# Hybrid layer: windowed attention, RWKV-style scan, merge and gated feed-forward

A Trainium2 kernel in raw Bass, and a series of changes to it. Each change is traced through the code, then its result is given.

The kernel computes one layer: normalised projections feed grouped-query attention and an RWKV-style recurrence, whose outputs are merged, projected and followed by a gated feed-forward part. Each weight tile is split into a high part by the Activation engine and a low part mostly by GpSimd, and the tensor engine adds three products per step into `dense[0]` or `dense[1]`, and in the merge also into `R[0]` or `R[1]`. Six further PSUM banks, `R[0]` to `R[5]`, hold the small products of attention and of the scan. For each of the 8 pairs the scan builds scores in the `g_bank` banks, forms a triangular inverse `Y` over five masked levels and a join, and then walks four blocks of 128 tokens with the state `S`. The five engine programs run independently, and counted semaphores such as `g_done`, `l_read`, `join_read` and `u_ready` order them.

## The inputs

The reference program's inputs, by name, type and shape:

~~~text
x: float32 [1, 512, 2048]
norm_mix: float32 [1, 2048]
norm_ffn: float32 [1, 2048]
norm_final: float32 [2048]
w_in: float32 [1, 2048, 8992]
attn_sinks: float32 [1, 16]
tshift_mix: float32 [1, 3360]
decay_up: float32 [1, 64, 1024]
decay_bias: float32 [1, 1024]
iclr_up: float32 [1, 64, 1024]
iclr_bias: float32 [1, 1024]
gate_up: float32 [1, 160, 1024]
k_k: float32 [1, 1024]
k_a: float32 [1, 1024]
r_k: float32 [1, 16, 64]
lnx_w: float32 [1, 1024]
lnx_b: float32 [1, 1024]
vres_down: float32 [0, 2048, 32]
vres_mix: float32 [0, 32]
vres_up: float32 [0, 32, 1024]
vres_bias: float32 [0, 1024]
w_branch_attn: float32 [1, 1024, 2048]
w_branch_rwkv: float32 [1, 1024, 2048]
w_out: float32 [1, 2048, 2048]
ffn_gate: float32 [1, 2048, 5632]
ffn_up: float32 [1, 2048, 5632]
ffn_down: float32 [1, 5632, 2048]
~~~

## The kernel

This version passes the check below. Parts that the changes do not touch are left out, as marked.

~~~python
import math
from contextlib import ExitStack
import numpy as np
import concourse.bass as bass
from concourse import mybir
P = 128
D_MODEL, T_SEQ = 2048, 512
KD = D_MODEL // P
HEADS, HD = 16, 64
KV_HEADS = 4
GROUP = HEADS // KV_HEADS
WIDTH = HEADS * HD
KV_WIDTH = KV_HEADS * HD
PAIRS = WIDTH // P
BLOCK = 128
OPERAND_ALIGN = 1024
NB = T_SEQ // BLOCK
CHUNK = 64
LEVELS = 5
HALF = P // 2
LAMBDA = math.exp(-0.5)
DECAY_RANK, ICLR_RANK, GATE_RANK = 64, 64, 160
FFN_HIDDEN = -(-8 * D_MODEL // (3 * 256)) * 256
GROUPS_F = 4
FG = FFN_HIDDEN // P // GROUPS_F
NORM_EPS, LNX_EPS = 1e-5, 64e-5
OUT_PARTS = (1, 1, 2, 4, 4, 4)
assert sum(OUT_PARTS) == KD
SLOT = KD * P
DSLOT = FG * P
QUARTER = SLOT // 4
STAGES = KV_HEADS // 2
ATT_TILES = 2 + GROUP
LOW0 = STAGES * ATT_TILES
N_LOW = 3
RW0 = LOW0 + N_LOW
RW_TILES = 7
MERGE0 = RW0 + PAIRS * RW_TILES
OUT0 = MERGE0 + KD
FFN0 = OUT0 + KD
FGRP = 2 * FG + KD
C_MUK, C_MUR, C_MUV, C_DB, C_IB, C_KK, C_KA, C_RK, C_LW, C_LB = range(10)
NCST = 10
UNITS = 2 * NB
ATT_FILL = ({"first": 8, "scores": 4, "probs0": 4, "probs1": 4, "out": 10},
            {"first": 8, "scores": 2, "probs0": 2, "probs1": 2, "out": 4})
FILL_TILE0 = (ATT_TILES, LOW0, RW0)
for _g in range(STAGES):
    assert (NB * (sum(ATT_FILL[_g].values()) - ATT_FILL[_g]["first"]) + ATT_FILL[_g]["first"]
            == (FILL_TILE0[_g + 1] - FILL_TILE0[_g]) * KD)
FILL = {"prep": 4, "tok": 3, "solve": 2, "level_a": 2, "level_b": 1, "join_a": 2, "join_b": 2,
# ... lines 52 to 55 left out
def index(i, per, off):
    return i * per + off, off % 2, i * (per // 2) + off // 2
def first_piece(s, q):
    return 2 * q + s + 1 if q < 2 else 5 + s
def ffn_index(g, i, off):
    off += FFN0
    return g * FGRP + i * 2 + off, off % 2, g * (FGRP // 2) + i + off // 2
class Arena:
    def __init__(self, nc, at):
        self.nc, self.at = nc, at
    def __call__(self, name, shape, dt=mybir.dt.float32):
        size = int(np.prod(shape)) * (1 if dt == mybir.dt.uint8 else 4)
        t = self.nc.alloc_sbuf_tensor_at(name, [P] + list(shape), dt, offset=self.at)
        self.at += -(-size // 32) * 32
        return t
def build_layer(nc, xT, w_slots, w_ups, w_gu, w_down, norms, pair_cst, low_mu,
                sinks, consts, scan_lq, level_masks, att_cst, out):
    f32, f32r, u8 = mybir.dt.float32, mybir.dt.float32r, mybir.dt.uint8
    ALU, ACT = mybir.AluOpType, mybir.ActivationFunctionType
    AX = mybir.AxisListType.X
    MUL, ADD, SUB = ALU.mult, ALU.add, ALU.subtract
    V, A, PE = nc.vector, nc.scalar, nc.tensor
    gates_dram = nc.dram_tensor("gates_dram", (4 * PAIRS, P, T_SEQ), f32, kind="Internal").ap()
    y_dram = nc.dram_tensor("y_dram", (2 * PAIRS, P, T_SEQ), f32, kind="Internal").ap()
    x2_dram = nc.dram_tensor("x2_dram", (KD, P, T_SEQ), f32, kind="Internal").ap()
# ... lines 81 to 94 left out
    proj = front("proj", [T_SEQ + 1])
    tmp1 = front("tmp1", [T_SEQ])
    ups = [front(f"ups{i}", [3, P]) for i in range(2)]
    start = Arena(nc, front.at)
    X = start("X", [KD, T_SEQ])
    sq = [start(f"sq{i}", [T_SEQ]) for i in range(5)]
    sqsum = start("sqsum", [T_SEQ])
    qkv = Arena(nc, front.at)
    qT = [qkv(f"qT{g}", [GROUP, T_SEQ]) for g in range(STAGES)]
    vtok = [qkv(f"vtok{g}", [NB, P]) for g in range(STAGES)]
    assert qkv.at <= start.at
    att = Arena(nc, start.at)
    kT = [att(f"kT{g}", [T_SEQ]) for g in range(STAGES)]
    vT = [att(f"vT{g}", [T_SEQ]) for g in range(STAGES)]
    pT = att("pT", [2, 2, T_SEQ])
    yatt = [att(f"yatt{g}", [GROUP, T_SEQ]) for g in range(STAGES)]
    att_const = att("att_const", [2 * BLOCK + HEADS])
    dist = att_const[:, 0:2 * BLOCK]
    slopes = att_const[:, 2 * BLOCK:2 * BLOCK + HEADS]
    sink = att("sink", [HEADS])
    rowmax, negmax, rowsum, sinkexp, rowinv = (
        [att(f"{n}{i}", [GROUP]) for i in range(4)]
        for n in ("rowmax", "negmax", "rowsum", "sinkexp", "rowinv"))
# ... lines 118 to 132 left out
        rw(n, [T_SEQ]) for n in ("kkbuf", "kap", "tmp2", "gbuf", "bonus"))
    scratch_end = rw.at
    zq = rw("zq", [NB, 2, P])
    lq = rw("lq", [2, NB, 3, P])
    Lt = rw("Lt", [2, NB, P])
    Ln = rw("Ln", [2, NB, CHUNK])
    Y = rw("Y", [2, NB, P])
    masks_f32 = Y[:].rearrange("p e t n -> p (e t n)")[:, 0:P + LEVELS * HALF]
    Xc = Lt[:, 0]
    join_x = Lt[0:CHUNK, 0].rearrange("p t n -> p (t n)")
    join_w = Lt[0:CHUNK, 1].rearrange("p t n -> p (t n)")
    W1 = rw("W1", [NB, HALF])
    Lcross = rw("Lcross", [2, NB, CHUNK])
    btok, ktok, vtk = (rw(n, [NB, P]) for n in ("btok", "ktok", "vtk"))
    lv, rhs, utok = (rw(n, [NB, P]) for n in ("lv", "rhs", "utok"))
    S, SA = rw("S", [P]), rw("SA", [P])
    gout = [rw(f"gout{i}", [T_SEQ]) for i in range(2)]
    back = Arena(nc, keep.at)
    M_hi, M_lo = back("M_hi", [KD, T_SEQ], f32r), back("M_lo", [KD, T_SEQ], f32r)
    late = Arena(nc, back.at)
# ... lines 153 to 171 left out
    with ExitStack() as ctx:
        def sem(name):
            return ctx.enter_context(nc.semaphore(name))
        dense = [ctx.enter_context(nc.psum_tensor(f"dense{i}", [P, T_SEQ], f32)) for i in range(2)]
        R = [ctx.enter_context(nc.psum_tensor(f"work{i}", [P, T_SEQ], f32)) for i in range(6)]
        RX, RW, RP = (R[3], R[2]), R[4], (R[5], R[0])
        RL = (R[2], R[0])
# ... lines 179 to 242 left out
        def first_key(b):
            return 0 if b else BLOCK
        def g_bank(w):
            return ((R[3], R[4]), (R[5], R[0]))[w % 2][w // 2 % 2]
        def by_block(ap):
            return ap.rearrange("p (t n) -> p t n", t=NB)
        def of_head(bank, e):
            return bank[0:CHUNK, e * NB * CHUNK:(e + 1) * NB * CHUNK].rearrange(
                "p (t n) -> p t n", t=NB)
        def R_half(bank):
            return bank[:, 0:NB * HALF].rearrange("p (t n) -> p t n", t=NB)
        def second_halves(ap, level):
            dims = "p t" if len(ap.shape) == 3 else "p"
            split = ap.rearrange(f"{dims} (g two n) -> {dims} g two n", two=2, n=2 << level)
            return split[:, :, :, 1, :] if len(ap.shape) == 3 else split[:, :, 1, :]
        def wide(ap, n):
            return ap.unsqueeze(1).to_broadcast([P, n, ap.shape[-1]])
        def tile_of(buf, m):
            return buf[:, m, :] if isinstance(m, int) else buf[:, bass.ds(m, 1), :].rearrange(
                "p a n -> p (a n)")
        class Fill:
            def __init__(self, step, counts=FILL):
                self.pos, self.step, self.counts = 0, step, counts
            def __call__(self, place):
                for _ in range(self.counts[place]):
                    self.step(self.pos // KD, self.pos % KD)
                    self.pos += 1
        block = ctx.enter_context(nc.Block())
        @block.sync
        def _(sp):
            def load(ix, src=None, cols=SLOT):
                n, s, _ = ix
                src = w_slots[n] if src is None else src
                if not (isinstance(n, int) and n < 2):
                    sp.wait_ge(lo_ready, n - 1)
                sp.dma_start(raw[s][:, 0:cols], src).then_inc(raw_loaded[s], 16)
            sp.dma_start(norm_g[:], norms).then_inc(norms_loaded, 16)
            half = SLOT // 2
            for g in range(KD // 2):
                sp.dma_start(X[:, 2 * g:2 * g + 2, :],
                             xT[2 * g:2 * g + 2].rearrange("k p t -> p k t")).then_inc(x_loaded[g], 16)
                if g < 2:
                    sp.dma_start(raw[g][:, 0:half], w_slots[g][:, 0:half]).then_inc(first_raw[g], 16)
                if g in (3, 5):
                    s = (g - 3) // 2
                    sp.dma_start(raw[s][:, half:SLOT], w_slots[s][:, half:SLOT]).then_inc(raw_loaded[s], 16)
            sp.dma_start(cst[:], consts).then_inc(cst_loaded, 16)
            load(index(0, 2, 2))
# ... lines 291 to 293 left out
            for n in range(3, RW0 + 2):
                load(index(0, 2, n))
            sp.wait_ge(pv_read, STAGES * NB)
            sp.wait_ge(yatt_stored, 16 * STAGES)
            sp.dma_start(scanlq[:], scan_lq).then_inc(rw_loaded, 16)
            sp.dma_start(masks_f32, level_masks).then_inc(rw_loaded, 16)
# ... lines 300 to 342 left out
            def load_down(g):
                with sp.Fori(0, KD // 2) as i:
                    for u in range(2):
                        load(ffn_index(g, i, 2 * FG + u), w_down[g * KD + i * 2 + u], DSLOT)
# ... lines 347 to 366 left out
                sp.dma_start(out[m:m + count].rearrange("k p t -> p k t"), resid[:, m:m + count, :]
                             ).then_inc(out_stored, 16)
                m += count
            sp.wait_ge(out_stored, 16 * len(OUT_PARTS))
        @block.gpsimd
        def _(pool):
            def low_part(ix, cols=SLOT):
                n, s, _ = ix
                pool.wait_ge(hi_ready, n + 1)
                nc.gpsimd.tensor_tensor(wlo[s][:, 0:cols], raw[s][:, 0:cols],
                                        whi[s][:, 0:cols].bitcast(f32), SUB).then_inc(lo_ready, 1)
            pool.wait_ge(lo_ready, 3)
            with pool.Fori(1, MERGE0 // 2) as i:
                for u in range(2):
                    low_part(index(i, 2, 1 + u))
            assert MERGE0 % 2
            low_part(index(0, 2, MERGE0))
            low_part(index(0, 2, MERGE0 + 1))
            for k in range(PAIRS):
                pool.wait_ge(yb_hi, k + 1)
# ... lines 387 to 399 left out
        def _(act):
# ... lines 401 to 404 left out
            for s in range(2):
                act.sem_inc(gate_stored[s], 16)
                act.sem_inc(x2_stored[s], 16)
            def copy(dst, src, scale=1.0):
                return A.activation(dst, src, ACT.Copy, scale=scale)
            def split(ix, cols=SLOT):
                n, s, h = ix
                act.wait_ge(raw_loaded[s], h * 16 + 16)
                if not (isinstance(n, int) and n < 2):
                    act.wait_ge(tile_done, n - 1)
                copy(whi[s][:, 0:cols], raw[s][:, 0:cols]).then_inc(hi_ready, 1)
            act.wait_ge(warm, 1)
            copy(tmp1[:, 0:1], proj[:, 0:1])
            act.wait_ge(norms_loaded, 16)
            def hi_part(k):
                act.wait_ge(x_loaded[k // 2], 16)
                copy(H_hi[:, k, :], X[:, k, :], norm_g[:, 0, k:k + 1]).then_inc(h_hi_ready, 1)
            def square(k):
                if k >= 5:
                    act.wait_ge(sq_used, k - 4)
                A.activation(sq[k % 5][:], X[:, k, :], ACT.Square).then_inc(sq_ready, 1)
            def first_split(s, q):
                if q % 2 == 0:
                    act.wait_ge((first_raw, raw_loaded)[q // 2][s], 16)
                at = slice(q * QUARTER, (q + 1) * QUARTER)
                copy(whi[s][:, at], raw[s][:, at]).then_inc(first_hi if q < 3 else hi_ready, 1)
            for q in range(4):
                first_split(0, q)
# ... lines 433 to 441 left out
            act.wait_ge(tile_done, 1)
            copy(kT[0][:], dense[0][:]).then_inc(evacuated, 1)
            for k in range(6, KD):
                square(k)
            split(index(0, 2, 3))
            act.wait_ge(tile_done, 2)
            copy(vT[0][:], dense[1][:]).then_inc(evacuated, 1)
            act.wait_ge(ms_ready, 1)
            A.activation(rstd1[:], rstd1[:], ACT.Sqrt).then_inc(rms_ready, 1)
            for n in range(2, ATT_TILES):
                split(index(0, 2, n + 2))
            for g in range(STAGES):
                def next_tile(tile, k):
                    if k == KD - 1:
                        split(index(0, 2, FILL_TILE0[g] + tile + 2))
                fill = Fill(next_tile, ATT_FILL[g])
                def exps(d, e):
                    W = 2 * (g * NB + d) + e
                    act.wait_ge(stats_ready, W + 1)
                    for h in range(GROUP):
                        p_h = probs[W % 4][:, h, first_key(d):2 * BLOCK]
                        A.activation(p_h, p_h, ACT.Exp,
                                     bias=negmax[W % 4][:, h:h + 1],
                                     accum_out=rowsum[W % 4][:, h:h + 1])
                    A.activation(sinkexp[W % 4][:], sinkexp[W % 4][:], ACT.Exp).then_inc(exp_done, 1)
                def turned(d, e):
                    act.wait_ge(pt_done, 2 * (g * NB + d) + e + 5)
                    if d:
                        copy(pT[:, e, 0, :], R[5][:])
                    copy(pT[:, e, 1, :], R[0][:]).then_inc(pt_read, 1)
                act.wait_ge(vt_done, g + 1)
                copy(vtok[g][:], by_block(R[0][:])).then_inc(vtok_ready, 1)
                for e in range(2):
                    exps(0, e)
                fill("first")
                for d in range(NB):
                    D = g * NB + d
# ... lines 479 to 498 left out
            for i in range(PAIRS // 2):
                for u in range(2):
                    p = i * 2 + u
                    c = cp[u]
                    def front_tile(j):
                        split(index(i, 2 * RW_TILES, RW0 + u * RW_TILES + j + 2))
# ... lines 505 to 521 left out
                    A.activation(icl[:], R[1][:], ACT.Sigmoid, bias=c[:, C_IB:C_IB + 1]
                                 ).then_inc(up_read, 1)
                    copy(gbuf[:], R[2][:]).then_inc(up_read, 1)
                    act.wait_ge(cum_ready, p + 1)
                    A.activation(a_in[:], csum[:], ACT.Exp, scale=-LAMBDA)
# ... lines 527 to 534 left out
                    for bank, dst, count in ((R[1], btok, 1), (R[2], ktok, 2), (R[0], vtk, 3)):
                        act.wait_ge(tok_done, p * 3 + count)
                        copy(dst[:], by_block(bank[:])).then_inc(tok_read, 1)
                    fill("tok")
                    for w in range(2 * NB):
                        act.wait_ge(g_read, p * (2 * NB) + w + 1)
                        copy(Lt[:, w % 2, w // 2, :], g_bank(w)[:, 0:P]).then_inc(l_read, 1)
                    fill("solve")
                    for e in range(2):
# ... lines 544 to 548 left out
                    act.wait_ge(lv_done, p + 1)
                    copy(lv[:], by_block(R[1][:])).then_inc(lv_read, 1)
                    for level in range(LEVELS):
                        act.wait_ge(w1_done, p * LEVELS + level + 1)
                        copy(W1[:], R_half(RW)).then_inc(w1_read, 1)
                        act.wait_ge(x_done, p * LEVELS + level + 1)
                        for e in range(2):
                            done = copy(Xc[heads[e], :, heads[0]], of_head(RX[0], e))
                        done.then_inc(x_read, 1)
                        fill("level_a")
                        fill("level_b")
                    act.wait_ge(join_w_done, p + 1)
                    copy(join_w, R[4][0:CHUNK, :]).then_inc(join_w_read, 1)
                    act.wait_ge(join_x_done, p + 1)
                    copy(join_x, R[3][0:CHUNK, :]).then_inc(join_x_read, 1)
                    fill("join_a")
                    fill("join_b")
                    for t in range(NB):
                        if t + 1 < NB:
                            act.wait_ge(s_ready, p * NB + t + 1)
                            copy(SA[:], S[:], carry[:, t:t + 1]).then_inc(sa_ready, 1)
                        act.wait_ge(m2_done, p * NB + t + 1)
                        copy(utok[:, t, :], R[3][:, 0:P]).then_inc(u_ready, 1)
                        if t:
                            fill("u")
# ... lines 574 to 577 left out
                    act.wait_ge(y_done, p + 1)
                    copy(csum[:], R[5][:]).then_inc(y_ready, 1)
                    fill("y")
                    act.wait_ge(cen_done, p + 1)
# ... lines 582 to 587 left out
            for k in range(KD - 1):
                act.wait_ge(ystage_loaded[k // 2], 16)
                copy(H_hi[:, k, :], ystage[:, k, :]).then_inc(yb_hi, 1)
            act.wait_ge(y_fin, PAIRS)
            copy(H_hi[:, KD - 1, :], bonus[:]).then_inc(yb_hi, 1)
            with act.Fori(0, KD // 2) as i:
                for u in range(2):
                    m = i * 2 + u
                    split(index(i, 2, MERGE0 + u + 2))
                    act.wait_ge(mrg_ready, m + 1)
                    copy(tile_of(M_hi, m), mrg[u][:]).then_inc(m_hi_ready, 1)
            with act.Fori(0, KD // 2) as i:
                for u in range(2):
# ... lines 601 to 605 left out
                    A.activation(sqx[:], x2[u][:], ACT.Square).then_inc(x2sq_ready, 1)
                    copy(tile_of(H_hi, m), x2[u][:], norm_g[:, 1, bass.ds(m, 1)]).then_inc(x2_hi, 1)
            act.wait_ge(ms2_ready, 1)
            A.activation(rstd[:], rstd[:], ACT.Sqrt).then_inc(rms2_ready, 1)
            def hidden(g, t, cols):
                for u in range(2):
                    if u == 1:
                        hn = g * FG + t
                        act.wait_ge(gate_n_ready, hn + 1)
                        A.activation(gate_s[:], gate_n[:], ACT.Silu).then_inc(silu_ready, 1)
                    split(ffn_index(g, t, u + 2), cols)
                    if u == 1:
                        act.wait_ge(hid_ready, hn + 1)
                        copy(tile_of(G_hi, t), hid[:]).then_inc(g_hi_ready, 1)
            def last_square(m):
                act.wait_ge(fin_ready, m + 1)
                act.wait_ge(acc_ready, m + KD + 1)
                A.activation(fsq[:], tile_of(resid, m), ACT.Square).then_inc(fsq_ready, 1)
            def hidden_tiles(g):
                with act.Fori(0, FG - 1) as t:
                    hidden(g, t, SLOT)
                hidden(g, FG - 1, DSLOT)
# ... lines 628 to 644 left out
        def _(dve):
# ... lines 646 to 648 left out
            def fence():
                V.drain()
# ... lines 651 to 653 left out
            def first_low(s, q):
                if q < 3:
                    dve.wait_ge(first_hi, first_piece(s, q))
                else:
                    dve.wait_ge(hi_ready, s + 1)
                at = slice(q * QUARTER, (q + 1) * QUARTER)
                V.tensor_tensor(wlo[s][:, at], raw[s][:, at], whi[s][:, at].bitcast(f32), SUB
                                ).then_inc(first_lo if q < 3 else lo_ready, 1)
            def add_square(k):
                dve.wait_ge(sq_ready, k + 1)
                fence()
                V.tensor_tensor(sqsum[:], sqsum[:], sq[k % 5][:], ADD).then_inc(sq_used, 1)
# ... lines 666 to 689 left out
            def evacuate(dst, n, s):
                dve.wait_ge(tile_done, n + 1)
                V.tensor_tensor(dst, rstd1[:], dense[s][:], MUL).then_inc(evacuated, 1)
            def evacuate_qkv(g, j):
                n = g * ATT_TILES + j
                if j == 0:
                    evacuate(kT[g][:], n, n % 2)
                elif j == 1:
                    evacuate(vT[g][:], n, n % 2)
                else:
                    dve.wait_ge(tile_done, n + 1)
                    V.scalar_tensor_tensor(qT[g][:, j - 2, :], dense[n % 2][:], HD ** -0.5, rstd1[:],
                                           MUL, MUL).then_inc(evacuated, 1)
            def shift(dst, mu, scratch=tmp1):
                fence()
                cur, prev = proj[:, 1:T_SEQ + 1], proj[:, 0:T_SEQ]
                V.tensor_tensor(scratch[:], prev, cur, SUB)
                fence()
                V.scalar_tensor_tensor(dst, scratch[:], mu, cur, MUL, ADD).then_inc(shifted, 1)
# ... lines 709 to 711 left out
            for g in range(STAGES):
                def next_tile(tile, k):
                    if k < KD - 1:
                        return
                    if g + 1 < STAGES:
                        evacuate_qkv(g + 1, tile)
                    else:
                        evacuate(proj[:, 1:T_SEQ + 1], LOW0 + tile, tile % 2)
                        shift(low[tile][:], lowmu[:, tile:tile + 1])
                fill = Fill(next_tile, ATT_FILL[g])
                def stats(d, e):
                    D = g * NB + d
                    W = 2 * D + e
# ... lines 725 to 743 left out
                def normalise(d, e):
                    W = 2 * (g * NB + d) + e
# ... lines 746 to 776 left out
            for i in range(PAIRS // 2):
                for u in range(2):
# ... lines 779 to 783 left out
                    def gate_step(tile, k):
                        if k < KD - 1:
                            return
                        dve.wait_ge(gate_stored[tile % 2], (p * 2 + tile // 2) * 16 + 16)
                        evacuate(gout[tile % 2][:], n0 + 3 + tile, (s0 + 3 + tile) % 2)
# ... lines 789 to 807 left out
                    V.tensor_tensor(carry[:, 0:NB - 1].unsqueeze(2),
                                    by_block(csum[:])[:, 0:NB - 1, P - 1:P],
                                    middle[:, 1:NB].unsqueeze(2), ADD)
                    V.tensor_tensor(zn, by_block(csum[:]), by_block(grow[:]), SUB).then_inc(cum_ready, 1)
                    V.tensor_scalar(tmp2[:], icl[:], 1.0, col(C_KA), SUB, MUL)
                    fence()
# ... lines 814 to 831 left out
                    fence()
                    V.tensor_tensor(icl[:], tmp1[:], grow[:], MUL).then_inc(prep_ready, 1)
                    evacuate(proj[:, 1:T_SEQ + 1], n0 + 2, s0)
                    shift(vbuf[:], col(C_MUV))
# ... lines 836 to 842 left out
                    for t in range(NB):
                        for e in range(2):
                            bank = g_bank(2 * t + e)
                            dve.wait_ge(g_done, p * (2 * NB) + 2 * t + e + 1)
                            dve.sem_inc(g_seen, 1)
                            V.copy_predicated(lq[:, e, t].rearrange("p a b -> p (a b)"), lq_keep[:],
# ... lines 849 to 852 left out
                    for level in range(LEVELS):
                        dve.wait_ge(x_done, p * LEVELS + level + 1)
                        for e in range(2):
                            done = V.tensor_copy(Xc[heads[e], :, heads[1]], of_head(RX[1], e))
                        done.then_inc(xb_read, 1)
                        fill("level_a")
                        for e in range(2):
                            dve.wait_ge(p2_done, p * (2 * LEVELS) + 2 * level + e + 1)
                            dve.sem_inc(p2_seen, 1)
                            mask = masks[:, P + level * HALF:P + (level + 1) * HALF]
                            V.copy_predicated(
                                second_halves(Y[:, e], level),
                                wide(mask, NB).rearrange("p t (g n) -> p t g n", n=2 << level),
                                R_half(RP[e]).rearrange("p t (g n) -> p t g n", n=2 << level)
                            ).then_inc(p2_read, 1)
                        fill("level_b")
                    V.memset(S[:], 0.0).then_inc(s_ready, 1)
                    fill("join_a")
                    dve.wait_ge(join_done, p + 1)
                    V.tensor_copy(Y[heads[0]].rearrange("p e t n -> p (e t) n")[:, :, heads[1]],
                                  R[5][heads[0], :].rearrange("p (g n) -> p g n", n=CHUNK)
                                  ).then_inc(join_read, 1)
                    fill("join_b")
                    for t in range(NB):
                        dve.wait_ge(m1_done, p * NB + t + 1)
                        if t == 0:
                            dve.wait_ge(lv_read, p + 1)
                        V.tensor_tensor(rhs[:, t, :], lv[:, t, :], R[2][:, 0:P], ADD
                                        ).then_inc(rhs_ready, 1)
                        if t:
                            fill("u")
# ... lines 884 to 907 left out
            for k in range(PAIRS, KD):
                dve.wait_ge(yb_hi, k + 1)
                V.tensor_tensor(H_lo[:, k, :], ystage[:, k, :] if k < KD - 1 else bonus[:],
                                H_hi[:, k, :].bitcast(f32), SUB).then_inc(rwkv_lo, 1)
            with dve.Fori(0, KD // 2) as i:
                for u in range(2):
# ... lines 914 to 926 left out
            with dve.Fori(0, KD // 2) as i:
                for u in range(2):
# ... lines 929 to 932 left out
                    dve.wait_ge(tile_done, m + OUT0 + 1)
                    V.tensor_tensor(x2[u][:], xin[u][:], bank[:], ADD).then_inc(bank_read, 1)
                    V.drain().then_inc(x2_ready, 1)
                    dve.wait_ge(x2sq_ready, m + 1)
# ... lines 937 to 961 left out
            def down_tile(g, i, u):
                n, s, _ = ffn_index(g, i, 2 * FG + u)
                m = i * 2 + u
                dve.wait_ge(tile_done, n + 1)
                V.tensor_tensor(tile_of(resid, m), tile_of(resid, m), dense[s][:], ADD
                                ).then_inc(bank_read, 1)
# ... lines 968 to 976 left out
            def last_down(i, u, add=True):
                down_tile(GROUPS_F - 1, i, u)
                V.drain().then_inc(fin_ready, 1)
                if add:
                    dve.wait_ge(fsq_ready, i * 2 + u + 1)
                    V.tensor_tensor(facc[:], facc[:], fsq[:], ADD).then_inc(acc_ready, 1)
# ... lines 983 to 996 left out
        def _(pe):
            pe.sem_inc(pt_done, 4)
            pe.sem_inc(ups_done, 2)
            def steps(s, bank, ks, first, last, hi=H_hi, lo=H_lo, w0=0):
                for k in ks:
                    wk = slice((k - w0) * P, (k - w0 + 1) * P)
                    PE.matmul(bank[:], whi[s][:, wk], hi[:, k, :], start=(k == first), stop=False)
                    PE.matmul(bank[:], whi[s][:, wk], lo[:, k, :], start=False, stop=False)
                    done = PE.matmul(bank[:], wlo[s][:, wk], hi[:, k, :], start=False, stop=(k == last))
                return done
            def front_tile(ix):
                n, s, _ = ix
                pe.wait_ge(lo_ready, n + 1)
                pe.wait_ge(evacuated, n + 1)
                steps(s, dense[s], range(KD), 0, KD - 1).then_inc(tile_done, 1)
# ... lines 1012 to 1034 left out
            for g in range(STAGES):
                def next_tile(tile, k):
                    n, s, _ = index(0, 2, FILL_TILE0[g] + tile)
                    if k == 0:
                        pe.wait_ge(lo_ready, n + 1)
                        pe.wait_ge(evacuated, n + 1)
                    done = steps(s, dense[s], [k], 0, KD - 1)
                    if k == KD - 1:
                        done.then_inc(tile_done, 1)
# ... lines 1044 to 1056 left out
                def turn(d, e):
                    W = 2 * (g * NB + d) + e
# ... lines 1059 to 1074 left out
                for d in range(NB):
                    D = g * NB + d
# ... lines 1077 to 1095 left out
            for i in range(PAIRS // 2):
                for u in range(2):
                    p = i * 2 + u
                    def tile_ix(j):
                        return index(i, 2 * RW_TILES, RW0 + u * RW_TILES + j)
                    def gate_step(tile, k):
                        n, s, _ = tile_ix(3 + tile)
                        if k == 0:
                            pe.wait_ge(lo_ready, n + 1)
                            pe.wait_ge(evacuated, n + 1)
                        done = steps(s, dense[s], [k], 0, KD - 1)
                        if k == KD - 1:
                            done.then_inc(tile_done, 1)
                    fill = Fill(gate_step)
                    front_tile(tile_ix(0))
                    pe.wait_ge(low_ready, 1)
                    pe.wait_ge(pv_read, STAGES * NB)
                    pe.wait_ge(ups_loaded[u], i * 16 + 16)
                    pe.wait_ge(cen_read, p + 1)
# ... lines 1115 to 1123 left out
                    pe.wait_ge(ksq_ready, p + 1)
                    PE.matmul(R[3][:], head_ones, tmp1[:], start=True, stop=True).then_inc(kn_done, 1)
                    front_tile(tile_ix(2))
                    fill("prep")
                    pe.wait_ge(prep_ready, p + 1)
                    PE.matmul(R[3][:], head_ones, tmp2[:], start=True, stop=True).then_inc(bonus_done, 1)
                    for bank, src in ((R[1], icl), (R[2], kap), (R[0], vbuf)):
                        if src is vbuf:
                            pe.wait_ge(shifted, p * 3 + N_LOW + 3)
                        for t in range(NB):
                            done = PE.transpose(bank[:, t * P:(t + 1) * P], src[:, t * P:(t + 1) * P],
                                                ident)
                        done.then_inc(tok_done, 1)
                    fill("tok")
                    pe.wait_ge(bonus_read, p + 1)
                    pe.wait_ge(tok_read, p * 3 + 3)
                    for t in range(NB):
                        for e in range(2):
                            w = 2 * t + e
                            bank = g_bank(w)
                            if w >= 4:
                                pe.wait_ge(l_read, p * (2 * NB) + w - 3)
                            tok = slice(t * P, (t + 1) * P)
                            both = zq[heads[e], t].rearrange("p a n -> p (a n)")
                            PE.matmul(bank[:, 0:2 * P], icl[heads[e], tok], both, start=True, stop=True)
                            PE.matmul(bank[:, 2 * P:4 * P], kap[heads[e], tok], both,
                                      start=True, stop=True).then_inc(g_done, 1)
                    fill("solve")
                    pe.wait_ge(g_read, (p + 1) * (2 * NB))
                    pe.wait_ge(l_read, (p + 1) * (2 * NB))
                    for e in range(2):
                        for t in range(NB):
                            done = PE.transpose(RL[e][:, t * P:(t + 1) * P], Lt[:, e, t, :], ident)
                        done.then_inc(ln_done, 1)
                    for t in range(NB):
                        for e in range(2):
# ... lines 1160 to 1164 left out
                    for level in range(LEVELS):
                        if level:
                            pe.wait_ge(p2_read, p * (2 * LEVELS) + 2 * level)
                        for t in range(NB):
                            for e in range(2):
# ... lines 1170 to 1178 left out
                                    done = PE.transpose(RX[c][0:CHUNK, at:at + CHUNK],
                                                        Y[rows, e, t, rows], ident[rows, rows])
                        done.then_inc(x_done, 1)
                        fill("level_a")
                        pe.wait_ge(x_read, p * LEVELS + level + 1)
                        pe.wait_ge(xb_read, p * LEVELS + level + 1)
                        pe.wait_ge(w1_read, p * LEVELS + level + 1)
                        for t in range(NB):
                            for e in range(2):
                                if level < LEVELS - 1 or e + t == 0:
                                    done = PE.matmul(RP[e][:, t * HALF:(t + 1) * HALF],
                                                     Xc[heads[e], t, :], W1[heads[e], t, :],
                                                     start=True, stop=True)
                                else:
                                    for lo in (0, CHUNK):
                                        mid, c0 = lo + CHUNK // 2, t * HALF + lo // 2
                                        done = PE.matmul(RP[e][lo:mid, c0:c0 + CHUNK // 2],
                                                         Xc[heads[e], t, lo:mid],
                                                         W1[heads[e], t, lo // 2:mid - lo // 2],
                                                         start=True, stop=True)
                                if t == NB - 1:
                                    done.then_inc(p2_done, 1)
                        fill("level_b")
                    pe.wait_ge(p2_read, (p + 1) * (2 * LEVELS))
                    pe.sem_inc(join_seen, 1)
                    first, second = heads
                    for e in range(2):
                        for t in range(NB):
                            at = slice((e * NB + t) * CHUNK, (e * NB + t + 1) * CHUNK)
                            done = PE.matmul(R[4][first, at], Lcross[second, e, t, :],
                                             Y[second, e, t, second], start=True, stop=True)
                    done.then_inc(join_w_done, 1)
                    for e in range(2):
                        for t in range(NB):
                            at = slice((e * NB + t) * CHUNK, (e * NB + t + 1) * CHUNK)
                            done = PE.transpose(R[3][first, at], Y[first, e, t, first],
                                                ident[first, first])
                    done.then_inc(join_x_done, 1)
                    fill("join_a")
                    pe.wait_ge(join_w_read, p + 1)
                    pe.wait_ge(join_x_read, p + 1)
                    pe.sem_inc(join_seen, 1)
                    for g in range(2 * NB):
                        at = slice(g * CHUNK, (g + 1) * CHUNK)
                        done = PE.matmul(R[5][first, at], join_x[:, at], join_w[:, at],
                                         start=True, stop=True)
                    done.then_inc(join_done, 1)
                    fill("join_b")
                    pe.wait_ge(join_read, p + 1)
                    for t in range(NB):
                        pe.wait_ge(s_ready, p * NB + t + 1)
                        PE.matmul(R[2][:, 0:P], zq[:, t, 0, :], S[:], start=True, stop=True
                                  ).then_inc(m1_done, 1)
                        PE.matmul(R[5][:, t * P:(t + 1) * P], S[:], zq[:, t, 1, :],
                                  start=True, stop=False, skip_group_check=True)
                        fill("rhs")
                        pe.wait_ge(rhs_ready, p * NB + t + 1)
                        for e in range(2):
                            done = PE.matmul(R[3][:, heads[e]], Y[:, e, t, :], rhs[:, t, heads[e]],
                                             start=True, stop=True)
                        done.then_inc(m2_done, 1)
                        fill("u")
                        pe.wait_ge(u_ready, p * NB + t + 1)
                        if t + 1 < NB:
                            PE.matmul(R[4][:, 0:P], btok[:, t, :], utok[:, t, :],
                                      start=True, stop=False)
                            PE.matmul(R[4][:, 0:P], ktok[:, t, :], vtk[:, t, :],
                                      start=False, stop=True).then_inc(m3_done, 1)
                        for e in range(2):
                            PE.matmul(R[5][heads[e], t * P:(t + 1) * P], utok[:, t, heads[e]],
                                      lq[:, e, t, 0, :], start=False, stop=False,
                                      skip_group_check=True)
                        for e in range(2):
                            done = PE.matmul(R[5][heads[e], t * P:(t + 1) * P], vtk[:, t, heads[e]],
                                             lq[:, e, t, 2, :], start=False, stop=True,
                                             skip_group_check=True)
                        if t + 1 == NB:
                            done.then_inc(y_done, 1)
                        fill("state")
                    fill("y")
                    pe.wait_ge(y_ready, p + 1)
                    PE.matmul(R[0][:], head_center, csum[:], start=True, stop=True).then_inc(cen_done, 1)
                    fill("center")
                    pe.wait_ge(cen_read, p + 2)
                    PE.matmul(R[1][:], head_mean, tmp1[:], start=True, stop=True).then_inc(var_done, 1)
            pe.wait_ge(evacuated, MERGE0 + 2)
            pe.wait_ge(cen_read, PAIRS + 1)
            pe.wait_ge(var_read, PAIRS + 1)
            halves = ((dense[1], dense[0]), (R[0], R[1]))
            for s in range(2):
                pe.wait_ge(lo_ready, MERGE0 + s + 1)
            def merge_steps(u, half, ks):
                lo_done, flag = ((attn_lo, attn_half), (rwkv_lo, tile_done))[half]
                for k in ks:
                    pe.wait_ge(lo_done, k + 1)
                    done = steps((MERGE0 + u) % 2, halves[u][half], [half * PAIRS + k],
                                 half * PAIRS, half * PAIRS + PAIRS - 1)
                    if k == PAIRS - 1:
                        done.then_inc(flag, 1)
# ... lines 1278 to 1282 left out
            with pe.Fori(1, KD // 2) as i:
                for u in range(2):
                    n, s, _ = index(i, 2, MERGE0 + u)
                    pe.wait_ge(lo_ready, n + 1)
                    pe.wait_ge(merge_read, n - MERGE0 - 1)
                    for half, flag in ((0, attn_half), (1, tile_done)):
                        ks = range(half * PAIRS, (half + 1) * PAIRS)
                        steps(s, halves[u][half], ks, ks[0], ks[-1]).then_inc(flag, 1)
            def later_tile(ix, ks=KD, hi=H_hi, lo=H_lo):
                n, s, _ = ix
                pe.wait_ge(lo_ready, n + 1)
                pe.wait_ge(bank_read, n - OUT0 + 1)
                steps(s, dense[s], range(ks), 0, ks - 1, hi, lo).then_inc(tile_done, 1)
            def tile_as_ready(ix, ready, count, depth=KD, hi=H_hi, lo=H_lo):
                n, s, _ = ix
                pe.wait_ge(lo_ready, n + 1)
                pe.wait_ge(bank_read, n - OUT0 + 1)
                pe.wait_ge(ready, count - 1)
                steps(s, dense[s], range(depth - 1), 0, depth - 1, hi, lo)
                pe.wait_ge(ready, count)
                steps(s, dense[s], [depth - 1], 0, depth - 1, hi, lo).then_inc(tile_done, 1)
            tile_as_ready(index(0, 2, OUT0), m_lo_ready, KD, KD, M_hi, M_lo)
            later_tile(index(0, 2, OUT0 + 1), KD, M_hi, M_lo)
# ... lines 1306 to 1308 left out
            def down_tiles(g):
                tile_as_ready(ffn_index(g, 0, 2 * FG), g_lo_ready, g * FG + FG, FG, G_hi, G_lo)
                later_tile(ffn_index(g, 0, 2 * FG + 1), FG, G_hi, G_lo)
                with pe.Fori(1, KD // 2) as i:
                    for u in range(2):
                        later_tile(ffn_index(g, i, 2 * FG + u), FG, G_hi, G_lo)
            tile_as_ready(ffn_index(0, 0, 0), x2_lo, KD)
            PE.matmul(R[2][:], ones, sqacc[:], start=True, stop=True).then_inc(ss2_done, 1)
            later_tile(ffn_index(0, 0, 1))
            with pe.Fori(1, FG) as t:
# ... lines 1319 to 1328 left out
            pe.wait_ge(fsq_ready, KD)
            PE.matmul(R[2][:], ones, fsq[:], start=False, stop=True).then_inc(ss2_done, 1)
def _tiles(w):
    k, n = w.shape
    return np.ascontiguousarray(w.reshape(k // P, P, n // P, P).transpose(2, 1, 0, 3)).reshape(n // P, P, k)
# ... lines 1334 to 1357 left out
def kernel(**inputs):
# ... lines 1359 to 1407 left out
    args = {n: nc.dram_tensor(n, v.shape, mybir.dt.from_np(v.dtype), kind="ExternalInput").ap()
            for n, v in arrays.items()}
    out = nc.dram_tensor("out", (KD, P, T_SEQ), mybir.dt.float32, kind="ExternalOutput").ap()
# ... lines 1411 to 1414 left out
~~~

## The check

Each version is built for the chip and then run in the instruction-level simulator with its race detector on. The run must end, and the outputs must be finite and agree with the reference within bounds. A version can fail by a data race (a PSUM bank conflict among them), a semaphore race, a deadlock, NaN or inf, wrong values, a read of memory that it has not written, or a refusal by the build. The simulator fills memory that was never written with NaN and refuses most reads of bytes that still belong to an earlier tile.

## Change 1, to the kernel above

~~~diff
--- before.py
+++ after.py
@@ -1138,16 +1138,17 @@
                     pe.wait_ge(bonus_read, p + 1)
                     pe.wait_ge(tok_read, p * 3 + 3)
                     for t in range(NB):
-                        for e in range(2):
-                            w = 2 * t + e
-                            bank = g_bank(w)
-                            if w >= 4:
-                                pe.wait_ge(l_read, p * (2 * NB) + w - 3)
-                            tok = slice(t * P, (t + 1) * P)
-                            both = zq[heads[e], t].rearrange("p a n -> p (a n)")
-                            PE.matmul(bank[:, 0:2 * P], icl[heads[e], tok], both, start=True, stop=True)
-                            PE.matmul(bank[:, 2 * P:4 * P], kap[heads[e], tok], both,
-                                      start=True, stop=True).then_inc(g_done, 1)
+                        tok = slice(t * P, (t + 1) * P)
+                        if t >= 2:
+                            pe.wait_ge(l_read, p * (2 * NB) + 2 * t - 2)
+                        for src, half in ((icl, 0), (kap, 2 * P)):
+                            for e in range(2):
+                                done = PE.matmul(g_bank(2 * t + e)[:, half:half + 2 * P],
+                                                 src[heads[e], tok],
+                                                 zq[heads[e], t].rearrange("p a n -> p (a n)"),
+                                                 start=True, stop=True)
+                                if src is kap:
+                                    done.then_inc(g_done, 1)
                     fill("solve")
                     pe.wait_ge(g_read, (p + 1) * (2 * NB))
                     pe.wait_ge(l_read, (p + 1) * (2 * NB))
~~~

The change issues the icl products of both heads, then the kap products of both, for each block `t`, and replaces the per-head `l_read` waits with one per block. Two things are to be checked: whether the single `l_read` wait covers both `g_bank` banks reused from block `t - 2`, and whether each `g_done` count still means that both halves of that head's bank are written.

`g_bank(w)` selects by `w % 2` and `w // 2 % 2`. With `w = 2 * t + e`, head 0 alternates `R[3]` and `R[4]`, and head 1 alternates `R[5]` and `R[0]`, so block `t` reuses the banks of items 2t-4 and 2t-3. The Activation loop adds one to `l_read` per item, in order, each time behind `act.wait_ge(g_read, p * (2 * NB) + w + 1)`. The new wait asks for `p * 8 + 2t - 2`, which means items 0 to 2t-3: items 0 and 1 at t = 2, items 0 to 3 at t = 3. Both reused banks are released before the first `icl` product.

Each `g_done` increment sits on a head's `kap` matmul, and the issue order is icl 0, icl 1, kap 0, kap 1. The Trainium skill's TensorE page states that matmuls complete in program order, so count 2t+1 implies columns 0-255 and 256-511 of head 0's bank, and 2t+2 those of head 1's. The `start=True` of `kap` clears written bits, not the `icl` data. While head 0's bank is read, the tensor engine writes other banks: head 1's, then block t + 1's pair; block t + 2 waits for `l_read`.

Verdict: it passes the check.

Result: the version passed the check.

## Change 2, on top of change 1

~~~diff
--- before.py
+++ after.py
@@ -29,6 +29,7 @@
 SLOT = KD * P
 DSLOT = FG * P
 QUARTER = SLOT // 4
+LOW_PIECES = 4
 STAGES = KV_HEADS // 2
 ATT_TILES = 2 + GROUP
 LOW0 = STAGES * ATT_TILES
@@ -139,8 +140,7 @@
     Y = rw("Y", [2, NB, P])
     masks_f32 = Y[:].rearrange("p e t n -> p (e t n)")[:, 0:P + LEVELS * HALF]
     Xc = Lt[:, 0]
-    join_x = Lt[0:CHUNK, 0].rearrange("p t n -> p (t n)")
-    join_w = Lt[0:CHUNK, 1].rearrange("p t n -> p (t n)")
+    join_x, join_w = (Lt[:, i].rearrange("p t n -> p (t n)")[:, 0:NB * CHUNK] for i in range(2))
     W1 = rw("W1", [NB, HALF])
     Lcross = rw("Lcross", [2, NB, CHUNK])
     btok, ktok, vtk = (rw(n, [NB, P]) for n in ("btok", "ktok", "vtk"))
@@ -373,8 +373,12 @@
             def low_part(ix, cols=SLOT):
                 n, s, _ = ix
                 pool.wait_ge(hi_ready, n + 1)
-                nc.gpsimd.tensor_tensor(wlo[s][:, 0:cols], raw[s][:, 0:cols],
-                                        whi[s][:, 0:cols].bitcast(f32), SUB).then_inc(lo_ready, 1)
+                piece = cols // LOW_PIECES
+                for i in range(LOW_PIECES):
+                    at = slice(i * piece, (i + 1) * piece)
+                    done = nc.gpsimd.tensor_tensor(wlo[s][:, at], raw[s][:, at],
+                                                   whi[s][:, at].bitcast(f32), SUB)
+                done.then_inc(lo_ready, 1)
             pool.wait_ge(lo_ready, 3)
             with pool.Fori(1, MERGE0 // 2) as i:
                 for u in range(2):
@@ -558,9 +562,11 @@
                         fill("level_a")
                         fill("level_b")
                     act.wait_ge(join_w_done, p + 1)
-                    copy(join_w, R[4][0:CHUNK, :]).then_inc(join_w_read, 1)
+                    copy(join_w, R[4][:, 0:NB * CHUNK]).then_inc(join_w_read, 1)
                     act.wait_ge(join_x_done, p + 1)
-                    copy(join_x, R[3][0:CHUNK, :]).then_inc(join_x_read, 1)
+                    for e in range(2):
+                        done = copy(join_x[heads[e]], R[3][0:CHUNK, e * NB * CHUNK:(e + 1) * NB * CHUNK])
+                    done.then_inc(join_x_read, 1)
                     fill("join_a")
                     fill("join_b")
                     for t in range(NB):
@@ -869,9 +875,9 @@
                     V.memset(S[:], 0.0).then_inc(s_ready, 1)
                     fill("join_a")
                     dve.wait_ge(join_done, p + 1)
-                    V.tensor_copy(Y[heads[0]].rearrange("p e t n -> p (e t) n")[:, :, heads[1]],
-                                  R[5][heads[0], :].rearrange("p (g n) -> p g n", n=CHUNK)
-                                  ).then_inc(join_read, 1)
+                    for e in range(2):
+                        done = V.tensor_copy(Y[heads[0], e, :, heads[1]], R_half(RP[e])[heads[0]])
+                    done.then_inc(join_read, 1)
                     fill("join_b")
                     for t in range(NB):
                         dve.wait_ge(m1_done, p * NB + t + 1)
@@ -1186,27 +1192,22 @@
                         pe.wait_ge(w1_read, p * LEVELS + level + 1)
                         for t in range(NB):
                             for e in range(2):
-                                if level < LEVELS - 1 or e + t == 0:
-                                    done = PE.matmul(RP[e][:, t * HALF:(t + 1) * HALF],
-                                                     Xc[heads[e], t, :], W1[heads[e], t, :],
+                                for c in range(2):
+                                    first_col = t * HALF + c * (HALF // 2)
+                                    done = PE.matmul(RP[e][heads[c], first_col:first_col + HALF // 2],
+                                                     Xc[heads[e], t, heads[c]],
+                                                     W1[heads[e], t, c * (HALF // 2):(c + 1) * (HALF // 2)],
                                                      start=True, stop=True)
-                                else:
-                                    for lo in (0, CHUNK):
-                                        mid, c0 = lo + CHUNK // 2, t * HALF + lo // 2
-                                        done = PE.matmul(RP[e][lo:mid, c0:c0 + CHUNK // 2],
-                                                         Xc[heads[e], t, lo:mid],
-                                                         W1[heads[e], t, lo // 2:mid - lo // 2],
-                                                         start=True, stop=True)
                                 if t == NB - 1:
                                     done.then_inc(p2_done, 1)
                         fill("level_b")
                     pe.wait_ge(p2_read, (p + 1) * (2 * LEVELS))
                     pe.sem_inc(join_seen, 1)
                     first, second = heads
-                    for e in range(2):
-                        for t in range(NB):
-                            at = slice((e * NB + t) * CHUNK, (e * NB + t + 1) * CHUNK)
-                            done = PE.matmul(R[4][first, at], Lcross[second, e, t, :],
+                    for t in range(NB):
+                        at = slice(t * CHUNK, (t + 1) * CHUNK)
+                        for e in range(2):
+                            done = PE.matmul(R[4][heads[e], at], Lcross[second, e, t, :],
                                              Y[second, e, t, second], start=True, stop=True)
                     done.then_inc(join_w_done, 1)
                     for e in range(2):
@@ -1219,10 +1220,11 @@
                     pe.wait_ge(join_w_read, p + 1)
                     pe.wait_ge(join_x_read, p + 1)
                     pe.sem_inc(join_seen, 1)
-                    for g in range(2 * NB):
-                        at = slice(g * CHUNK, (g + 1) * CHUNK)
-                        done = PE.matmul(R[5][first, at], join_x[:, at], join_w[:, at],
-                                         start=True, stop=True)
+                    for t in range(NB):
+                        at = slice(t * CHUNK, (t + 1) * CHUNK)
+                        for e in range(2):
+                            done = PE.matmul(RP[e][first, at], join_x[heads[e], at],
+                                             join_w[heads[e], at], start=True, stop=True)
                     done.then_inc(join_done, 1)
                     fill("join_b")
                     pe.wait_ge(join_read, p + 1)
@@ -1231,7 +1233,7 @@
                         PE.matmul(R[2][:, 0:P], zq[:, t, 0, :], S[:], start=True, stop=True
                                   ).then_inc(m1_done, 1)
                         PE.matmul(R[5][:, t * P:(t + 1) * P], S[:], zq[:, t, 1, :],
-                                  start=True, stop=False, skip_group_check=True)
+                                  start=(t == 0), stop=False, skip_group_check=True)
                         fill("rhs")
                         pe.wait_ge(rhs_ready, p * NB + t + 1)
                         for e in range(2):
~~~

The change splits `low_part` into pieces, computes the products of every level per 64-row chunk and the join products per head, and sets `start` on the `S` matmuls into `R[5]` only at `t == 0`. Two things are to be checked: whether the written bits of every later column block of `R[5]` are clear when its `S` matmul arrives, and whether the narrower `RP[e]` products cover every element that the masks let `copy_predicated` take.

At t = 0 the `S` matmul writes `R[5][:, 0:128]` with `start=True` on 128 partitions. The Trainium skill's PSUM page says this clears the bits of the whole 2 KiB bank on every quadrant written, join leftovers included, and sets only the written columns. Block t's head products touch only block t's columns; other products go to `R[2]`, `R[3]`, `R[4]` or `dense`. Columns 128-511 are thus clear when their `S` matmul comes, and it overwrites.

`second_halves` pairs halves of `2 << level`, at most 32, so a pair stays inside one 64-chunk, and columns 32c to 32c+31 of each `HALF` belong to chunk c. The new products write `heads[c]` against exactly those. The skipped elements would multiply one chunk's `Xc` by the other's `W1`; the join fills Y's upper cross block.

The join is consistent: `join_x[heads[e]]` and `join_w[heads[e]]` meet in `RP[e]` columns 0-255, which `R_half(RP[e])` reads. Pieces of 512 or 352 columns tile `SLOT` and `DSLOT`, and each Q7 core runs in order, so the last piece's increment covers all four.

Verdict: it passes the check.

Result: the version passed the check.

## Change 3, to the kernel above

~~~diff
--- before.py
+++ after.py
@@ -869,9 +869,9 @@
                     V.memset(S[:], 0.0).then_inc(s_ready, 1)
                     fill("join_a")
                     dve.wait_ge(join_done, p + 1)
-                    V.tensor_copy(Y[heads[0]].rearrange("p e t n -> p (e t) n")[:, :, heads[1]],
-                                  R[5][heads[0], :].rearrange("p (g n) -> p g n", n=CHUNK)
-                                  ).then_inc(join_read, 1)
+                    for e in range(2):
+                        done = V.tensor_copy(Y[heads[0], e, :, heads[1]], R_half(RP[e])[heads[0]])
+                    done.then_inc(join_read, 1)
                     fill("join_b")
                     for t in range(NB):
                         dve.wait_ge(m1_done, p * NB + t + 1)
~~~

The change replaces the single vector copy of the join result out of `R[5]` with one copy per head out of `RP[e]`. Two things are to be checked: whether the join matmuls counted by `join_done` leave each head's product in the bank and columns that `R_half(RP[e])` reads, and whether `join_read` holds back every later write of both banks until both copies end.

The join matmuls run `for g in range(2 * NB)` and all eight write `R[5][first, at]` with `at` starting at `g * CHUNK`. With g = e * 4 + t, head 0 fills columns 0-255 of `R[5]` and head 1 fills columns 256-511. `RP` is `(R[5], R[0])`, and `R_half` takes columns 0-255. The copy for e = 0 is right. The copy for e = 1 reads `R[0]`, where no join product lands: it holds level products, the last level's on 32 rows by 32 columns of each block and earlier ones around them, including elements the masks were there to drop. Head 1's real join result is never copied.

`join_read` rises on the second copy, behind the first on the in-order vector queue, and the tensor engine waits for it before the `S` matmuls, so that place holds.

The foreign block in `Y[heads[0], 1, :, heads[1]]` enters the `R[3]` product, hence `utok`, then `S` for the next block, then `R[5]` and `csum`. The error grows from block to block, and `PE.matmul(R[0][:], head_center, csum[:]` carries it into `R[0]`, whose use gives non-finite values.

Verdict: it produces NaN or inf.

Result: the version produced NaN or inf.

~~~text
NonfiniteError: dt.float32@work0_set:[[512, 128], [1, 512]]_acted has 3328 nonfinite elements, 5.078125%
~~~

## Change 4, on top of change 2

~~~diff
--- before.py
+++ after.py
@@ -1241,21 +1241,29 @@
                                              start=True, stop=True)
                         done.then_inc(m2_done, 1)
                         fill("u")
+                        if t + 1 == NB:
+                            for tt in range(NB):
+                                cols = slice(tt * P, (tt + 1) * P)
+                                for e in range(2):
+                                    PE.matmul(R[5][heads[e], cols], vtk[:, tt, heads[e]],
+                                              lq[:, e, tt, 2, :], start=False, stop=False,
+                                              skip_group_check=True)
+                                if tt < t:
+                                    for e in range(2):
+                                        PE.matmul(R[5][heads[e], cols], utok[:, tt, heads[e]],
+                                                  lq[:, e, tt, 0, :], start=False, stop=True,
+                                                  skip_group_check=True)
                         pe.wait_ge(u_ready, p * NB + t + 1)
                         if t + 1 < NB:
                             PE.matmul(R[4][:, 0:P], btok[:, t, :], utok[:, t, :],
                                       start=True, stop=False)
                             PE.matmul(R[4][:, 0:P], ktok[:, t, :], vtk[:, t, :],
                                       start=False, stop=True).then_inc(m3_done, 1)
-                        for e in range(2):
-                            PE.matmul(R[5][heads[e], t * P:(t + 1) * P], utok[:, t, heads[e]],
-                                      lq[:, e, t, 0, :], start=False, stop=False,
-                                      skip_group_check=True)
-                        for e in range(2):
-                            done = PE.matmul(R[5][heads[e], t * P:(t + 1) * P], vtk[:, t, heads[e]],
-                                             lq[:, e, t, 2, :], start=False, stop=True,
-                                             skip_group_check=True)
                         if t + 1 == NB:
+                            for e in range(2):
+                                done = PE.matmul(R[5][heads[e], t * P:(t + 1) * P], utok[:, t, heads[e]],
+                                                 lq[:, e, t, 0, :], start=False, stop=True,
+                                                 skip_group_check=True)
                             done.then_inc(y_done, 1)
                         fill("state")
                     fill("y")
~~~

The change moves the `vtk` and `utok` products into `R[5]` from each block's iteration to the last one, issuing most of them before its `u_ready` wait. Two things are to be checked: whether the `S` product of every block of `R[5]` still has its written bits set when the deferred matmuls add to it, and whether the `u_ready` waits already passed cover each `utok[:, tt]` read early.

The `S` matmul of t = 0 alone has `start=True`: it clears the whole bank's written bits on all four quadrants and sets columns 0-127. Those of t = 1, 2 and 3 have `start=False`, find their own 128 columns clear, overwrite them and set their bits. Everything issued between goes to `R[2]`, `R[3]`, `R[4]` or, through `fill`, to `dense`, so no later clear touches `R[5]`. The deferred matmuls follow the t = 3 `S` matmul in program order, when all 512 columns are set. Each therefore adds, and every block receives its `S`, `vtk` and `utok` terms once.

The Activation engine raises `u_ready` once per `copy(utok[:, t, :], R[3][:, 0:P])`. The wait still stands in every iteration, so at t = 3 the tensor engine has already passed `p * NB + 3`, which covers `utok` blocks 0, 1 and 2. The guard `if tt < t` admits just those three. Block 3 is read after the wait for `p * NB + 4`. `vtk` was complete at `tok_read`, and `y_done` sits on the last matmul into `R[5]`, which completes after the others.

Verdict: it passes the check.

Result: the version passed the check.

## Change 5, to the kernel above

~~~diff
--- before.py
+++ after.py
@@ -101,11 +101,11 @@
     sqsum = start("sqsum", [T_SEQ])
     qkv = Arena(nc, front.at)
     qT = [qkv(f"qT{g}", [GROUP, T_SEQ]) for g in range(STAGES)]
+    kT = [qkv(f"kT{g}", [T_SEQ]) for g in range(STAGES)]
+    vT = [qkv(f"vT{g}", [T_SEQ]) for g in range(STAGES)]
     vtok = [qkv(f"vtok{g}", [NB, P]) for g in range(STAGES)]
     assert qkv.at <= start.at
     att = Arena(nc, start.at)
-    kT = [att(f"kT{g}", [T_SEQ]) for g in range(STAGES)]
-    vT = [att(f"vT{g}", [T_SEQ]) for g in range(STAGES)]
     pT = att("pT", [2, 2, T_SEQ])
     yatt = [att(f"yatt{g}", [GROUP, T_SEQ]) for g in range(STAGES)]
     att_const = att("att_const", [2 * BLOCK + HEADS])
~~~

The change allocates `kT` and `vT` from the `qkv` arena, over the bytes of `X`, instead of from `att`, which moves `vtok` and the remaining `att` buffers. Two things are to be checked: whether every read of the part of `X` beneath `kT[0]` and `vT[0]` is finished before each is written, and whether the moved `vtok` and `att` buffers overlap nothing still in use.

`X` and the `qkv` arena both begin at `front.at`. One `[T_SEQ]` row takes 2048 bytes per partition, so `qT0` and `qT1`, of four rows each, end at offset 16384. `kT[0]` then occupies 16384 to 18431, which is exactly `X[:, 8, :]`, and `vT[0]` falls on `X[:, 10, :]`.

The Activation program issues `copy(kT[0][:], dense[0][:])` after `act.wait_ge(tile_done, 1)`, and only then runs `for k in range(6, KD): square(k)`. The square of k = 8, into `sq[3]`, reads `X[:, 8, :]` after the copy has been issued over it. Its only wait is `act.wait_ge(sq_used, 4)`, which says nothing about the copy, so the read races with that write. Even in strict order it would square a projection in place of the input and spoil `sqsum`, so a chip is harmed too.

The other place is not what decides: `vtok` moves to offsets 24576 to 28671, inside `X`, and its write follows all sixteen squares in the program. `att` still starts at `start.at`, beyond `sqsum`.

Verdict: it fails with a data race.

Result: the version failed with a data race.

~~~text
RaceCondition: Single-core race (core 0)
READ(X_68) without proper synchronization with prior op WRITE(kT0_77) which is Activation instruction #33, but this READ is only synchronized with Activation instructions through #29.
Prior Instruction I-825 : ACT Activation wait:S[tile_done]>=1 out=[dt.float32@kT0_77_set:[[512, 128], [1, 512]]] in=[dt.float32@dense0_set:[[512, 128], [1, 512]], 0, 1, 0] func=ActivationFunctionType.Copy  update:S[evacuated]++1
Current Instruction I-831 : ACT Activation wait:S[sq_used]>=4 out=[dt.float32@sq3_72_set:[[512, 128], [1, 512]]] in=[dt.float32@X_68_set+4096:[[8192, 128], [1, 512]], 0, 1, 0] func=ActivationFunctionType.Square  update:S[sq_ready]++1
~~~

## Change 6, on top of change 2

~~~diff
--- before.py
+++ after.py
@@ -875,9 +875,9 @@
                     V.memset(S[:], 0.0).then_inc(s_ready, 1)
                     fill("join_a")
                     dve.wait_ge(join_done, p + 1)
-                    for e in range(2):
-                        done = V.tensor_copy(Y[heads[0], e, :, heads[1]], R_half(RP[e])[heads[0]])
-                    done.then_inc(join_read, 1)
+                    V.tensor_copy(Y[heads[0]].rearrange("p e t n -> p (e t) n")[:, :, heads[1]],
+                                  R[5][heads[0], :].rearrange("p (g n) -> p g n", n=CHUNK)
+                                  ).then_inc(join_read, 1)
                     fill("join_b")
                     for t in range(NB):
                         dve.wait_ge(m1_done, p * NB + t + 1)
@@ -1241,21 +1241,29 @@
                                              start=True, stop=True)
                         done.then_inc(m2_done, 1)
                         fill("u")
+                        if t + 1 == NB:
+                            for tt in range(NB):
+                                cols = slice(tt * P, (tt + 1) * P)
+                                for e in range(2):
+                                    PE.matmul(R[5][heads[e], cols], vtk[:, tt, heads[e]],
+                                              lq[:, e, tt, 2, :], start=False, stop=False,
+                                              skip_group_check=True)
+                                if tt < t:
+                                    for e in range(2):
+                                        PE.matmul(R[5][heads[e], cols], utok[:, tt, heads[e]],
+                                                  lq[:, e, tt, 0, :], start=False, stop=True,
+                                                  skip_group_check=True)
                         pe.wait_ge(u_ready, p * NB + t + 1)
                         if t + 1 < NB:
                             PE.matmul(R[4][:, 0:P], btok[:, t, :], utok[:, t, :],
                                       start=True, stop=False)
                             PE.matmul(R[4][:, 0:P], ktok[:, t, :], vtk[:, t, :],
                                       start=False, stop=True).then_inc(m3_done, 1)
-                        for e in range(2):
-                            PE.matmul(R[5][heads[e], t * P:(t + 1) * P], utok[:, t, heads[e]],
-                                      lq[:, e, t, 0, :], start=False, stop=False,
-                                      skip_group_check=True)
-                        for e in range(2):
-                            done = PE.matmul(R[5][heads[e], t * P:(t + 1) * P], vtk[:, t, heads[e]],
-                                             lq[:, e, t, 2, :], start=False, stop=True,
-                                             skip_group_check=True)
                         if t + 1 == NB:
+                            for e in range(2):
+                                done = PE.matmul(R[5][heads[e], t * P:(t + 1) * P], utok[:, t, heads[e]],
+                                                 lq[:, e, t, 0, :], start=False, stop=True,
+                                                 skip_group_check=True)
                             done.then_inc(y_done, 1)
                         fill("state")
                     fill("y")
~~~

The change restores the single vector copy of the join result from `R[5]` and defers the `vtk` and `utok` products into `R[5]` to the last block. Two things are to be checked: whether all columns of `R[5]` that the copy reads hold both heads' join products at `join_done`, and whether each block's `S` product keeps its written bits until the deferred matmuls add to it.

In the version it starts from, the join writes `RP[e][first, at]` with `at` inside columns 0-255, and `RP` is `(R[5], R[0])`. Head 0's four products fill `R[5]` columns 0-255; head 1's fill `R[0]` columns 0-255. The restored copy reads all 512 columns of `R[5][heads[0], :]` as eight groups of 64 and spreads them over (e, t). Groups 0-3 are head 0's results. Groups 4-7, columns 256-511, are not join products at all: the last printed writer there is the `kap` product of t = 2 and e = 1, raw unmasked scores. `join_done` is counted correctly, but head 1's result stays behind in `R[0]`.

The deferred products are in order. `start=(t == 0)` leaves every `S` block's bits set until they arrive, and three passed `u_ready` waits cover `utok` blocks 0 to 2.

Head 1's block of `Y` therefore holds raw scores, built from operands with exponential factors. It goes through `utok` and `S` from block to block, into `R[5]`, `csum` and the `head_center` product in `R[0]`, and what is computed from `R[0]` is not finite.

Verdict: it produces NaN or inf.

Result: the version produced NaN or inf.

~~~text
NonfiniteError: dt.float32@work0_set:[[512, 128], [1, 512]]_acted has 10162 nonfinite elements, 15.5059814453125%
~~~
